# A change to a kernel

A Trainium2 kernel in raw Bass. Each change is traced through the code before it is run; then its result is given, and at the end why.

## The inputs

From the reference program:

~~~python
D_MODEL = 1024
BATCH = 1
SEQ = 256
DEPTH = 1
GDN_HEADS = 4
GDN_HEAD_DIM = 128
MLSTM_HEADS = 4
MLSTM_HEAD_DIM = 128
GDN_W = GDN_HEADS * GDN_HEAD_DIM
MLSTM_W = MLSTM_HEADS * MLSTM_HEAD_DIM
CONV_WIDTH = 4
GDN_CHUNK = 64
MLSTM_CHUNK = 64
PROJ_SIZES = (3 * GDN_W, GDN_W, GDN_HEADS, GDN_HEADS,
              2 * MLSTM_W, MLSTM_W, MLSTM_W, MLSTM_HEADS, MLSTM_HEADS)
PROJ_DIM = sum(PROJ_SIZES)
MEM_TOKENS = 256
XA_HEADS = 4
XA_HEAD_DIM = D_MODEL // XA_HEADS
PEER_HEADS = 8
PEER_N_KEYS = 128
PEER_N_EXPERTS = PEER_N_KEYS * PEER_N_KEYS
PEER_TOPK = 16
PEER_HALF = 128
PEER_QUERY_DIM = 2 * PEER_HALF
PEER_BLOCK = 128
NORM_EPS = 1e-6
DEPTH_2 = 2
N_A_LAYERS = DEPTH_2 // 2
N_B_LAYERS = DEPTH_2 - N_A_LAYERS
DN_ALPHA = (2.0 * DEPTH_2) ** 0.25
DN_BETA = (8.0 * DEPTH_2) ** -0.25
LN_EPS = 1e-5
FFN_DIM = int(math.ceil(8 * D_MODEL / 3 / 256)) * 256
SGU_HIDDEN = 4 * D_MODEL
SGU_HALF = SGU_HIDDEN // 2
SGU_GROUPS = 8
SGU_GROUP_DIM = SGU_HALF // SGU_GROUPS
def setup_inputs(seed=0):
    out = dict(first_inputs(seed))
    for name, value in second_inputs(seed + 1).items():
        if name != "x":
            out[name + "_2"] = value
    return out
def setup_inputs(seed=0):
    import zlib
    import numpy as np
    out = dict(_drawn_inputs(seed))
    spreads = {}
    factors = {'norm_mix_w': 5.847,
     'gdn_norm_w': 8.0,
     'mlstm_i_bias': 23.307,
     'mlstm_norm_w': 54.413,
     'norm_xa_w': 8.0,
     'norm_mem_w': 8.0,
     'norm_ffn_w': 64.0,
     'norm_final_w': 24.575,
     'rel_table_2': 3.962,
     'sgu_ln_g_2': 8.0,
     'sgu_ln_b_2': 51.489,
     'sgu_b_s_2': 4.709,
     'cmp_b1_2': 24.497}
    for name, (base, spread) in spreads.items():
        noise = np.random.default_rng([zlib.crc32(name.encode()), seed]).standard_normal(out[name].shape)
        drawn = base * np.exp(spread * noise) if base else spread * noise
        out[name] = jnp.asarray(drawn.astype(out[name].dtype))
    for name, factor in factors.items():
        out[name] = (out[name] * factor).astype(out[name].dtype)
    return out
~~~

## The kernel

This version passes the check below. Parts that the changes do not touch are left out, as marked.

~~~python
from contextlib import ExitStack, contextmanager
import numpy as np
import concourse.bass as bass
from concourse import mybir
F32 = mybir.dt.float32
U32 = mybir.dt.uint32
F32R = mybir.dt.float32r
ALU = mybir.AluOpType
ACT = mybir.ActivationFunctionType
AX_X = mybir.AxisListType.X
P = 128
D = 1024
SEQ = 256
TILES = SEQ // P
DC = D // P
COLS = 256
SLOT = DC * COLS
RING = 3
BUFFERS = 3
# ... lines 20 to 23 left out
HD = 128
CHUNK = 64
NCHUNK = SEQ // CHUNK
GW = HEADS * HD
# ... lines 28 to 30 left out
KEYS = 128
# ... lines 32 to 81 left out
class Signals:
    def __init__(self, nc, ctx, size):
        self.pools = [[ctx.enter_context(nc.semaphore(f"stage_{'even' if n == 0 else 'odd'}_{m}"))
                       for m in range(size)] for n in range(2)]
        self.stage = 0
        self.taken = 0
    def new(self):
        self.taken += 1
        return self.pools[self.stage % 2][self.taken - 1]
    def next_stage(self):
        self.stage += 1
        self.taken = 0
# ... lines 94 to 97 left out
class Weights:
    def __init__(self, ring, loaded, used):
        self.ring, self.loaded, self.used = ring, loaded, used
        self.segments = []
        self.count = 0
        self.issued = 0
        self.taken = 0
        self.hold = 1 << 30
# ... lines 106 to 113 left out
    def slot(self, g):
        return self.ring[:, g % RING, :]
# ... lines 116 to 128 left out
    def issue(self, sp, end):
        end = min(end, self.count)
        while self.issued < end:
            g = self.issued
            start, units, sources = [s for s in self.segments if s[0] <= g][-1]
            per = len(sources)
            body = RING // per
            u, k = divmod(g - start, per)
            last = min(start + units * per, end)
            turns = (last - g) // RING
            if k == 0 and per == RING and turns >= 3 and g >= RING:
                with sp.Fori(0, turns) as i:
                    for b in range(body):
                        for kk in range(per):
                            at = g + b * per + kk
                            self._one(sp, at, sources[kk], u + b + body * i, at // RING + i)
                self.issued += turns * RING
            else:
                self._one(sp, g, sources[k], u, g // RING)
                self.issued += 1
class Split:
    def __init__(self, k, ctx, name, shape):
        self.hi = k.sb(ctx, name + "_hi", shape, F32R)
        self.lo = k.sb(ctx, name + "_lo", shape, F32R)
    def at(self, *index):
        return self.hi[index], self.lo[index]
class Splitter:
    def __init__(self, k, ctx, g0, buffers=BUFFERS):
        self.k, self.g0, self.buffers = k, g0, buffers
        self.parts = k.split_parts
        if self.parts is None:
            self.parts = k.sb(ctx, "split_slots", [P, buffers, 2, SLOT], F32R)
        self.begun = 1 if k.begun == g0 else 0
        self.before = k.before
        self.high_done = k.sig.new()
        self.eaten = k.sig.new()
    def buffer(self, n):
        return (self.g0 + n) % self.buffers
    def high(self, act, n, i=0, per=0):
# ... lines 168 to 170 left out
        act.wait_ge(self.k.w.loaded[g % RING], 16 * (g // RING + per // RING * i + 1))
        if n >= self.buffers:
            act.wait_ge(self.eaten, n - self.buffers + 1 + per * i)
        elif self.before:
            act.wait_ge(*self.before.splits_eaten)
        for half in range(2):
            p = slice(half * SLOT // 2, (half + 1) * SLOT // 2)
            act.activation(self.parts[:, b, 0, p], self.k.w.slot(g)[:, p], ACT.Copy).then_inc(self.high_done, 1)
    def low(self, dve, n, i=0, per=0):
        if n < self.begun:
            return
        g, b = self.g0 + n, self.buffer(n)
        for half in range(2):
            p = slice(half * SLOT // 2, (half + 1) * SLOT // 2)
            dve.wait_ge(self.high_done, 2 * (n - self.begun) + half + 1 + 2 * per * i)
            ins = dve.tensor_tensor(self.parts[:, b, 1, p], self.k.w.slot(g)[:, p], self.parts[:, b, 0, p].bitcast(F32),
                                    ALU.subtract)
        ins.then_inc(self.k.w.used[g % RING], 1)
    def ready(self, pe, n, i=0, per=0):
        g = self.g0 + n
        pe.wait_ge(self.k.w.used[g % RING], g // RING + per // RING * i + 1)
    def panel(self, n):
        return [self.parts[:, self.buffer(n), q, :].rearrange("p (c n) -> p c n", c=DC) for q in range(2)]
    def rows(self, n):
        return [self.parts[:, self.buffer(n), q, :].rearrange("p (r n) -> p r n", r=2) for q in range(2)]
# ... lines 196 to 203 stand in the diff
    def highs(self, act):
        for half in range(2):
            self.high(act, half)
    def lows(self, dve):
        for half in range(2):
# ... lines 209 to 221 stand in the diff
    def __init__(self, splits_eaten, highed=None, written=None, banks_read=(), parts=None, turn=None):
        self.splits_eaten, self.highed, self.written, self.banks_read = splits_eaten, highed, written, banks_read
        self.parts, self.turn = parts, turn
        self.waited = 0
    def rows_high(self, pe):
        for signal, value in self.banks_read:
            pe.wait_ge(signal, value)
        if self.highed:
            pe.wait_ge(*self.highed)
    def rows_low(self, pe):
        if self.written:
            pe.wait_ge(*self.written)
    def part(self, pe, m, i):
        if m == 0 and i == 0:
            for signal, value in self.banks_read:
                pe.wait_ge(signal, value)
        value = self.parts(m, i)
        if value > self.waited:
            self.waited = value
            pe.wait_ge(self.written[0], value)
def high_first(pe, before, out, operands, x_on_right):
    started = []
    def banks():
# ... lines 245 to 288 left out
def passes(pe, out, left, right, start, stop):
    (lh, ll), (rh, rl) = left, right
    pe.matmul(out, lh, rh, start=start, stop=False)
    pe.matmul(out, lh, rl, start=False, stop=False)
    return pe.matmul(out, ll, rh, start=False, stop=stop)
def split_high(act, dst, src, scale=1.0):
    return act.activation(dst, src, ACT.Copy, scale=scale)
def split_low(dve, dst, src, hi, scale=1.0):
    return dve.scalar_tensor_tensor(dst, src, scale, hi.bitcast(F32), ALU.mult, ALU.subtract)
class Program:
    def __init__(self, nc, ctx, a):
        self.nc, self.ctx, self.a = nc, ctx, a
        self.names = {}
        self.split_parts = None
        self.begun = None
        self.open = None
        self.before = None
        self.gains_free = None
        self.sig = Signals(nc, ctx, 68)
        ring = self.sb(ctx, "ring", [P, RING, SLOT])
        loaded = [ctx.enter_context(nc.semaphore(f"slot_loaded_{r}")) for r in range(RING)]
        used = [ctx.enter_context(nc.semaphore(f"slot_used_{r}")) for r in range(RING)]
        self.w = Weights(ring, loaded, used)
        self.x = self.sb(ctx, "x_natural", [P, TILES, D])
        self.xT = Split(self, ctx, "x_transposed", [P, DC, SEQ])
        self.ident = self.sb(ctx, "ident", [P, P])
# ... lines 315 to 320 stand in the diff
        self.bias_spread = ctx.enter_context(nc.semaphore("bias_spread"))
        self.table_landed = ctx.enter_context(nc.semaphore("bias_table_landed"))
        self.masks_landed = ctx.enter_context(nc.semaphore("masks_landed"))
        self.boot = ctx.enter_context(nc.semaphore("booted"))
        self.psum = ctx.enter_context(nc.psum_tensor("banks", [P, 8, 512], F32))
    def sb(self, ctx, name, shape, dt=F32):
        self.names[name] = self.names.get(name, 0) + 1
        if self.names[name] > 1:
# ... lines 329 to 337 stand in the diff
    def joined_stages(self):
        self.sig.next_stage()
        with self.nc.Block() as block:
            self.open, self.before = block, None
            @block.gpsimd
# ... lines 343 to 354 left out
    def stream(self, sp):
        self.w.issue(sp, min(self.w.taken + RING, self.w.hold))
# ... lines 357 to 362 left out
def use_slot(pe, k, g, turn=None):
    pe.wait_ge(k.w.loaded[g % RING], 16 * ((g // RING if turn is None else turn) + 1))
def used_slot(engine, k, g, turn=None):
    engine.wait_ge(k.w.used[g % RING], (g // RING if turn is None else turn) + 1)
def linker(engine, step):
    count = [0]
    def link(ins):
        count[0] += 1
        ins.then_inc(step, 1)
        engine.wait_ge(step, count[0])
    return link
# ... lines 374 to 377 left out
class Begun:
    def __init__(self, k):
        self.x_landed = [k.sig.new() for _ in range(TILES)]
        self.ident_landed, self.gain_landed, self.cols_landed, self.ones_landed, self.zeroed = (k.sig.new() for _ in range(5))
        self.high, self.written = (k.sig.new() for _ in range(2))
def begin_program(k, begun, gain, bias, padded):
# ... lines 384 to 386 left out
    def _(sp):
        for i in range(TILES):
            sp.dma_start(k.x[:, i, :], a["x"][0][i * P:(i + 1) * P, :]).then_inc(begun.x_landed[i], 16)
        sp.dma_start(gain, a["norm_mix_w"].partition_broadcast(P).rearrange("p a d -> p (a d)")).then_inc(begun.gain_landed, 16)
        k.w.issue(sp, RING)
        sp.dma_start(k.cols[:, :], a["parameter_columns"]).then_inc(begun.cols_landed, 16)
        sp.dma_start(k.ones[:, :], consts[:, C_ONES, :]).then_inc(begun.ones_landed, 16)
    @block.scalar
    def _(act):
        act.dma_start(k.ident[:, :], consts[:, C_IDENT, :]).then_inc(begun.ident_landed, 16)
    @block.vector
    def _(dve):
        dve.memset(k.eps[:, 0:1], EPS).then_inc(k.boot, 1)
        dve.memset(k.eps[:, 1:2], LN_EPS).then_inc(k.boot, 1)
        dve.memset(padded[:, :, 0:3], 0.0).then_inc(begun.zeroed, 1)
        dve.memset(bias.table[32:33, :], NEG).then_inc(begun.zeroed, 1)
COL_MIX, COL_XA, COL_MEM, COL_FFN, COL_CONV, COL_B1 = 0, 8, 16, 24, 32, 112
def turn_chunks(pe, k, src, tile, ready, first=0, normed=None, own=range(8)):
    for c in own:
        if normed is not None and c % 4 == 0:
            pe.wait_ge(normed, 2 * tile + c // 4 + 1)
        ins = pe.transpose(k.psum[:, first + 2 * tile + c // 4, c % 4 * P:(c % 4 + 1) * P], src[:, c * P:(c + 1) * P],
# ... lines 409 to 417 stand in the diff
    warm = k.sb(ctx, "unused_root", [P, 1])
    squared, rooted, recip, normed, banks = (k.sig.new() for _ in range(5))
    highs, lows = split_turned(k, 4, k.xT, banks, begun.high, begun.written)
    begin = Beginning(k)
    @block.scalar
    def _(act):
        act.wait_ge(k.boot, 2)
        act.activation(warm[:, :], k.eps[:, 0:1], ACT.Sqrt)
        for i in range(TILES):
            act.wait_ge(begun.x_landed[i], 16)
            act.activation(xn[:, i, :], k.x[:, i, :], ACT.Square, accum_out=stat[:, 0, i:i + 1]).then_inc(squared, 1)
            act.wait_ge(squared, i + 1)
            act.activation(stat[:, 1, i:i + 1], stat[:, 0, i:i + 1], ACT.Sqrt, bias=k.eps[:, 0:1], scale=1.0 / D
                           ).then_inc(rooted, 1)
        highs(act, 0, 2)
        begin.highs(act)
        highs(act, 2, 4)
    @block.vector
    def _(dve):
        for i in range(TILES):
            dve.wait_ge(rooted, i + 1)
            dve.reciprocal(stat[:, 2, i:i + 1], stat[:, 1, i:i + 1]).then_inc(recip, 1)
            if i == 0:
                dve.wait_ge(begun.gain_landed, 16)
            dve.wait_ge(recip, i + 1)
            for n in range(2):
                own = slice(n * D // 2, (n + 1) * D // 2)
                dve.scalar_tensor_tensor(xn[:, i, own], k.x[:, i, own], stat[:, 2, i:i + 1], gain[:, own],
                                         ALU.mult, ALU.mult).then_inc(normed, 1)
# ... lines 447 to 458 left out
def split_turned(k, first, dst, banks, high, written):
    def highs(act, at=0, end=4):
        for b in range(at, end):
            act.wait_ge(banks, b + 1)
            split_high(act, dst.hi[bank_part(b)], bank4(k, first + b)).then_inc(high, 1)
    def lows(dve, at=0, end=4):
        for b in range(at, end):
            dve.wait_ge(high, b + 1)
            split_low(dve, dst.lo[bank_part(b)], bank4(k, first + b), dst.hi[bank_part(b)]).then_inc(written, 1)
    return highs, lows
def split_banks(k, first, dst, banks, high, written):
    def highs(act):
        for b in range(4):
            act.wait_ge(banks, b + 1)
            split_high(act, dst.hi[:, 2 * b:2 * b + 2, :], bank2(k, first + b)).then_inc(high, 1)
    def lows(dve):
        for b in range(4):
            dve.wait_ge(high, b + 1)
            split_low(dve, dst.lo[:, 2 * b:2 * b + 2, :], bank2(k, first + b), dst.hi[:, 2 * b:2 * b + 2, :]
                      ).then_inc(written, 1)
# ... lines 479 to 481 left out
def panels(k, items, small=None, along=None):
# ... lines 483 to 485 left out
    with ExitStack() as ctx, k.stage() as block:
        split = Splitter(k, ctx, g0)
        act_read, dve_read, narrow_landed, narrow_high, narrow_low, narrow_done = (k.sig.new() for _ in range(6))
        read = ((act_read, len(by_act) + (1 if small else 0)), (dve_read, len(by_dve)))
# ... lines 490 to 534 left out
        def _(act):
# ... lines 536 to 545 left out
            for m in range(len(items)):
                if m + BUFFERS < len(items):
                    split.high(act, m + BUFFERS)
                if m in by_act:
                    func, scale = items[m][3], items[m][4]
# ... lines 551 to 622 left out
        own = slice(i * P, (i + 1) * P)
        for half in range(2):
# ... lines 625 to 632 left out
        added = k.sig.new()
# ... lines 634 to 661 left out
        sq = k.sb(ctx, "qk_squares", [P, 8, SEQ])
# ... lines 663 to 672 left out
        tapped, shaped, squared, sums, rooted, inverted, normed, scaled, gates_landed, expd, logs, cums, turned, copied, gstep = \
# ... lines 674 to 932 left out
        diag, low, up, rowexp, A, Y, W, X = (mats(n) for n in
            ("gc_diagonal", "decay_low", "decay_up", "row_exp", "A", "AtW", "inv_T", "inv"))
# ... lines 935 to 937 left out
        vs, ps, acts, pools, picked, multiplied, squared, Ys, updated = (k.sig.new() for _ in range(9))
# ... lines 939 to 1110 left out
        gain = k.sb(ctx, "head_gains", [P, HD + GW])
        vs, ps, acts, pools, landed, gained, panel_done, panel_read = (k.sig.new() for _ in range(8))
# ... lines 1113 to 1116 left out
        read, squares, gates = (s.go, s.mh), (diag, work), (s.z, s.mo)
# ... lines 1118 to 1122 left out
        def quad(bank, p=slice(0, P)):
            return k.psum[p, bank, :].rearrange("p (h d) -> p h d", h=HEADS)
        def two(bank, p=slice(0, P)):
# ... lines 1126 to 1234 left out
            def low(f):
                split.low(dve, f)
# ... lines 1237 to 1442 left out
def mixer_output(k, s, dst, gains):
    with ExitStack() as ctx, k.stage() as block:
        banks, high, written = (k.sig.new() for _ in range(3))
        gains_landed = k.sig.new()
        highs, lows = split_turned(k, 4, dst, banks, high, written)
        begin = Beginning(k)
# ... lines 1449 to 1470 left out
        k.before = Before((written, 4), (high, 4), (written, 4), parts=lambda m, i: 2 * i + m // 2 + 1)
    return gains_landed, 32
class PositionBias:
    def __init__(self, k, ctx):
        self.table = k.sb(ctx, "relative_table", [33, NH])
        self.onehot = k.sb(ctx, "bucket_onehot", [33, DISTS])
        self.rows = k.sb(ctx, "bias_by_distance", [NH, DISTS])
class MixerState:
    def __init__(self, k, ctx):
        def sb(name, shape):
            return k.sb(ctx, name, shape)
# ... lines 1482 to 1513 left out
def attend_memory(k, qT, kT, v):
    DH = D // HEADS
    scale = DH ** -0.5
    with ExitStack() as ctx, k.stage() as block:
# ... lines 1518 to 1520 left out
        scored, maxed, negated, expd, recip, scaled, turned, copied, mixed, high, written = (k.sig.new() for _ in range(11))
        highs, lows = split_banks(k, 4, k.xT, mixed, high, written)
        begin, before = Beginning(k), k.before
# ... lines 1524 to 1527 left out
        def _(pe):
# ... lines 1529 to 1543 left out
            for h in range(HEADS):
                pe.wait_ge(copied, h + 1)
                for half in range(2):
                    for m in range(2):
                        lo = h * DH + half * P
# ... lines 1549 to 1552 left out
        def _(dve):
# ... lines 1554 to 1558 left out
            for h in range(HEADS):
                dve.wait_ge(expd, 2 * (h + 1))
                dve.reciprocal(c[:, 3, 2 * h:2 * h + 2], c[:, 2, 2 * h:2 * h + 2]).then_inc(recip, 1)
                dve.wait_ge(recip, h + 1)
# ... lines 1563 to 1567 left out
        def _(act):
            act.wait_ge(*before.splits_eaten)
            begin.highs(act)
            for e in range(PAIRS):
                h, i = e // 2, e % 2
                act.wait_ge(negated, h + 1)
                act.activation(prob[:, e, :], k.psum[:, h, i * SEQ:(i + 1) * SEQ], ACT.Exp, bias=c[:, 1, e:e + 1],
                               scale=scale, accum_out=c[:, 2, e:e + 1]).then_inc(expd, 1)
            for h in range(HEADS):
                act.wait_ge(turned, h + 1)
                act.activation(probT[:, h, :, :], bank2(k, 4 + h), ACT.Copy).then_inc(copied, 1)
            highs(act)
        k.idle_pool(block)
        k.before = Before((written, 4), (high, 4), (written, 4), parts=lambda m, i: m + 1)
# ... lines 1582 to 1584 left out
def peer(k):
    with ExitStack() as ctx:
        room = ExpertRoom(k, ctx)
        k.split_parts = room.splits
        k.w.hold = k.w.taken + PEER_HEADS
        pick_and_run_experts(k, room)
        k.split_parts = None
    k.w.hold = 1 << 30
class ExpertRoom:
    def __init__(self, k, ctx):
        with ExitStack() as early:
# ... lines 1596 to 1601 stand in the diff
    def __init__(self, k, ctx):
        def sb(name, *shape, dt=F32):
            return k.sb(ctx, name, [P, *shape], dt)
        self.qT = sb("peer_q_T", HALVES, SEQ)
        self.keysT = sb("sub_keys_T", HALVES, KEYS)
        self.score = sb("key_scores", PEER_HEADS, 4, KEYS)
        self.rest = sb("scores_without_top", 4, KEYS)
        self.top = sb("top_scores", PEER_HEADS, 4, TOPK)
        self.topi = sb("top_keys_int", PEER_HEADS, 4, TOPK, dt=U32)
        self.topf = sb("top_keys", PEER_HEADS, 4, TOPK)
        self.cand = sb("candidates", TILES, TOPK, TOPK)
        self.crest = sb("candidates_without_top", TILES, TOPK * TOPK)
        self.best = sb("best", TILES, PEER_HEADS, TOPK)
        self.pos = sb("best_position", PEER_HEADS, TILES, TOPK, dt=U32)
        self.ab = sb("position_parts_int", TILES, 2, TOPK, dt=U32)
        self.abf = sb("position_parts", TILES, 2, TOPK)
        self.hit = [sb(f"position_hits_{b}", 4, TOPK, TOPK) for b in range(2)]
        self.picked = sb("picked_row_and_column", 4, PICKS)
        self.gate = sb("picked_gates", TILES, PICKS)
        self.col = sb("gate_sums", 2, TILES * PEER_HEADS)
class ExpertTiles:
    def __init__(self, k, ctx, g0):
        self.k, self.g0 = k, g0
        self.tables = [k.a["peer_u"], k.a["peer_v"][0].rearrange("(i j) d -> j i d", j=KEYS)]
        self.sixths = k.w.ring[:, :, :].rearrange("p r (f n) -> p (r f) n", f=2)
        self.hi = k.sb(ctx, "expert_hi", [P, 2, D], F32R)
        self.lo = k.sb(ctx, "expert_lo", [P, 2, D], F32R)
        self.high_done, self.low_done, self.eaten = (k.sig.new() for _ in range(3))
        self.first = 2 * ((g0 + PEER_HEADS) % RING)
# ... lines 1631 to 1634 left out
    def halves(self, n, half):
        own = slice(half * D // 2, (half + 1) * D // 2)
        return self.hi[:, n % 2, own], self.lo[:, n % 2, own]
# ... lines 1638 to 1645 left out
    def high(self, act, n, half):
        if half == 0:
            act.wait_ge(self.k.expert_landed[n % 6], 16 * (n // 6 + 1))
        if n >= 2:
            act.wait_ge(self.eaten, 2 * (n - 2) + half + 1)
        split_high(act, self.halves(n, half)[0], self.landing(n, half)).then_inc(self.high_done, 1)
    def low(self, dve, n, half):
        dve.wait_ge(self.high_done, 2 * n + half + 1)
        hi, lo = self.halves(n, half)
        split_low(dve, lo, self.landing(n, half), hi).then_inc(self.low_done, 1)
DEPTH = 47
FILL_FROM = 2
SLOT_LOWS = {(0, 1): 4, (1, 0): 5, (1, 7): 6, (1, 14): 7}
# ... lines 1659 to 1661 left out
LAST_SCATTER = KEYS - 4
# ... lines 1663 to 1667 left out
def pick_and_run_experts(k, room):
    g0 = k.w.take(PEER_HEADS)
    with ExitStack() as ctx, k.stage() as block:
        split = Splitter(k, ctx, g0)
        r = room.picks
        tiles = ExpertTiles(k, ctx, g0)
        acts = room.acts
        numbers = k.sb(ctx, "key_numbers", [P, KEYS])
        picksT = k.sb(ctx, "picks_T", [P, 3, SEQ])
        gelu = k.sb(ctx, "gelu", [P, 2, SEQ])
        with ExitStack() as early:
# ... lines 1679 to 1684 stand in the diff
        @block.sync
        def _(sp):
            sp.dma_start(numbers[:, :], k.a["constants"][:, C_IOTA * P:(C_IOTA + 1) * P]).then_inc(numbered, 16)
            sp.dma_start(r.keysT[:, :, :], k.a["peer_sub_keys"].rearrange("d (m n) -> d m n", n=KEYS)).then_inc(landed, 16)
# ... lines 1689 to 1694 stand in the diff
        def _(pe):
            def panel(m):
                if m >= 4:
                    pe.wait_ge(q_copied, m - 3)
                split.ready(pe, m)
                wh, wl = split.panel(m)
                for j in range(2):
                    own = slice(j * P, (j + 1) * P)
                    for c in range(DC):
                        ins = passes(pe, k.psum[:, m % 4, j * SEQ:(j + 1) * SEQ], (wh[:, c, own], wl[:, c, own]),
                                     k.xT.at(slice(0, P), c), c == 0, c == DC - 1)
                ins.then_inc(split.eaten, 1)
# ... lines 1707 to 1716 left out
            def u_products(m):
                if m >= 2:
                    pe.wait_ge(gelus, m - 1)
                for half in range(2):
                    pe.wait_ge(tiles.low_done, 2 * m + half + 1)
                    hi, lo = (part.rearrange("p (c n) -> p c n", c=DC // 2) for part in tiles.halves(m, half))
# ... lines 1723 to 1726 left out
                    ins.then_inc(tiles.eaten, 1)
            def turn_picks():
                pe.wait_ge(reduced, PEER_HEADS)
                for i in range(TILES):
                    for s in range(2):
                        at = (2 * s + i) * P
                        ins = pe.transpose(k.psum[:, 4, at:at + P], r.picked[:, 2 * i + s, :], k.ident[:, :])
                ins.then_inc(turned, 1)
                pe.wait_ge(vs, 5)
                for i in range(TILES):
                    ins = pe.transpose(k.psum[:, 5, i * P:(i + 1) * P], r.gate[:, i, :], k.ident[:, :])
                ins.then_inc(turned, 1)
            def scatter(g):
                pe.wait_ge(onehots, (GROUP + 1) * (g + 1))
                if g >= 4:
                    pe.wait_ge(multiplied, g - 3)
                for q in range(GROUP):
# ... lines 1744 to 1749 stand in the diff
                    pe.wait_ge(multiplied, GROUPS)
# ... lines 1751 to 1761 stand in the diff
            pe.wait_ge(landed, 16)
            for h in range(PEER_HEADS):
                scores(h)
                if h + 2 < PEER_HEADS:
                    panel(h + 2)
            for m in range(KEYS):
                u_products(m)
                if m == DEPTH + 1:
# ... lines 1770 to 1777 stand in the diff
                split.finished(act, m)
                act.activation(r.qT[:, 2 * m:2 * m + 2, :], bank2(k, m % 4), ACT.Copy).then_inc(q_copied, 1)
            def scores(h):
                act.wait_ge(scored, h + 1)
                act.activation(r.score[:, h, :, :], k.psum[:, 4 + h % 2, :].rearrange("p (a n) -> p a n", a=4),
                               ACT.Copy).then_inc(score_copied, 1)
            def activate(m):
                act.wait_ge(tiles.eaten, 2 * m + 2)
# ... lines 1786 to 1790 left out
                if seen < SEQ:
                    ins = act.activation(acts[:, m, seen:], product(m)[:, seen:], ACT.Gelu)
                ins.then_inc(gelus, 1)
            def place(g, done):
                act.wait_ge(made, g + 1)
                src = k.psum[:, g % 4, :].rearrange("p (q m) -> p m q", q=GROUP)
                act.activation(acts[:, done:, GROUP * g:GROUP * (g + 1)], src[:, done:, :], ACT.Copy).then_inc(placed, 1)
            def weights_high(m):
                if m >= 4:
                    act.wait_ge(tiles.eaten, 2 * KEYS + 2 * (m - 4) + 2)
                split_high(act, weighted[:, m % 4, 0, :], acts[:, m, :]).then_inc(w_high, 1)
# ... lines 1802 to 1813 left out
            for m in range(KEYS):
                tiles.high(act, m + 2, 0)
                activate(m)
                tiles.high(act, m + 2, 1)
                if m == DEPTH - 2:
                    act.wait_ge(vs, 2)
                    act.activation(r.gate[:, :, :].rearrange("p i n -> p (i n)"),
                                   r.best[:, :, :, :].rearrange("p i h n -> p (i h n)"), ACT.Exp).then_inc(expd, 1)
                if m == DEPTH + 1:
                    act.wait_ge(turned, 1)
                    act.activation(picksT[:, 0:2, :], bank2(k, 4), ACT.Copy).then_inc(copied, 1)
# ... lines 1825 to 1827 left out
            act.wait_ge(gated, KEYS - 1 - FIRST_SCATTER)
            for m in range(2):
                weights_high(m)
            for m in range(KEYS):
                if m + 2 < KEYS:
# ... lines 1833 to 1838 stand in the diff
            for h in range(PEER_HEADS):
                pool.wait_ge(hits, h + 1)
                part = r.hit[h % 2][:, :, :, :]
                pool.tensor_tensor(part, part, r.topf[:, h, :, :].unsqueeze(2).broadcast_to([P, 4, TOPK, TOPK]),
                                   ALU.mult).then_inc(chosen, 1)
        @block.vector
        def _(dve):
            done = [0]
            lows = [0]
            def fill(upto):
                if lows[0] < upto:
                    tiles.low(dve, lows[0] // 2, lows[0] % 2)
                    lows[0] += 1
# ... lines 1852 to 1926 left out
            for h in range(PEER_HEADS):
                most = 0 if h < FILL_FROM else 4 + per_head * (h - FILL_FROM)
                pauses = [0]
                def between():
                    slot = SLOT_LOWS.get((h, pauses[0]))
# ... lines 1932 to 1959 left out
            for m in range(FIRST_SCATTER, KEYS):
# ... lines 1961 to 1968 left out
                    multiply(g, m + 1)
            for m in range(2):
                weights_low(m)
            for m in range(KEYS):
                if m + 2 < KEYS:
# ... lines 1974 to 2022 stand in the diff
    sp.dma_start(gains[:, 1, :], k.a["ln_b_2"][layer, n].partition_broadcast(P)).then_inc(landed, 16)
class PostNorm:
    def __init__(self, k, ctx, split, gains, which, slots, final=False, squares=None, last=False):
        self.last = last
        self.k, self.split, self.gains, self.which, self.slots = k, split, gains, which, slots
        self.sq = k.sb(ctx, "centred_squares", [P, TILES, D]) if squares is None else squares
        self.stat = k.sb(ctx, "norm_stats", [P, 6, TILES])
        (self.gains_landed, self.tile_done, self.summed, self.negated, self.squared, self.rooted, self.recip, self.gained,
         self.normed, self.banks, self.highed, self.written) = (k.sig.new() for _ in range(12))
        self.begin = None if final else Beginning(k)
        self.gains_free = k.gains_free
        self.free = slots - BUFFERS
        self.halves = [slice(n * D // 2, (n + 1) * D // 2) for n in range(2)]
# ... lines 2036 to 2039 left out
    def store(self, sp):
        k = self.k
        sp.wait_ge(self.gains_landed, 32)
        if not self.begin:
            for i in range(TILES):
                sp.wait_ge(self.normed, 2 * i + 2)
                sp.dma_start(k.a["out"][0][i * P:(i + 1) * P, :], k.x[:, i, :]).then_inc(k.stored, 16)
            sp.wait_ge(k.stored, 16 * TILES)
    def low(self, dve, b):
        dst = self.k.xT
        dve.wait_ge(self.highed, b + 1)
        split_low(dve, dst.lo[bank_part(b)], bank4(self.k, 4 + b), dst.hi[bank_part(b)]).then_inc(self.written, 1)
    def high(self, act, b):
        act.wait_ge(self.banks, b + 1)
        split_high(act, self.k.xT.hi[bank_part(b)], bank4(self.k, 4 + b)).then_inc(self.highed, 1)
    def vector(self, dve):
        k, gains, stat = self.k, self.gains, self.stat
# ... lines 2057 to 2059 left out
        for i in range(TILES):
            x = k.x[:, i, :]
            dve.wait_ge(self.tile_done, i + 1)
            dve.scalar_tensor_tensor(x, x, DN_ALPHA, accumulated(k, i), ALU.mult, ALU.add,
                                     accum_out=stat[:, 0, i:i + 1]).then_inc(self.summed, 1)
# ... lines 2065 to 2079 left out
    def scalar(self, act):
        k, stat = self.k, self.stat
# ... lines 2082 to 2085 left out
        for i in range(TILES):
# ... lines 2087 to 2090 left out
            act.activation(self.sq[:, i, :], k.x[:, i, :], ACT.Square, bias=stat[:, 1, i:i + 1],
                           accum_out=stat[:, 2, i:i + 1]).then_inc(self.squared, 1)
            act.wait_ge(self.squared, i + 1)
            act.activation(stat[:, 3, i:i + 1], stat[:, 2, i:i + 1], ACT.Sqrt, bias=k.eps[:, 1:2],
                           scale=1.0 / D).then_inc(self.rooted, 1)
# ... lines 2096 to 2098 left out
    def ends(self):
        self.k.before = Before((self.tile_done, TILES), (self.highed, 4), (self.written, 4), ((self.written, 1),),
                               turn=self.turn_last)
        self.k.gains_free = self.normed
    def turn_last(self, pe, chunks):
        turn_chunks(pe, self.k, self.k.x[:, 1, :], 1, self.banks, 4, self.normed, chunks)
# ... lines 2105 to 2116 left out
    own = slice(i * P, (i + 1) * P)
    for half in range(2):
        cols = slice(half * 512, (half + 1) * 512)
        ins = passes(pe, k.psum[:, 2 * i + half, :], (aT[0][:, own], aT[1][:, own]), (w[0][:, cols], w[1][:, cols]),
                     start, stop)
# ... lines 2122 to 2165 left out
class RmsNorm:
    def __init__(self, k, ctx, split, gain, gain_landed, slots, begin):
        self.k, self.split, self.gain, self.gain_landed = k, split, gain, gain_landed
        self.xn = k.sb(ctx, "normed_rows", [P, TILES, D])
        self.stat = k.sb(ctx, "row_stats", [P, 3, TILES])
        self.warm = k.sb(ctx, "unused_root", [P, 1])
        (self.tile_done, self.added, self.squared, self.rooted, self.recip, self.normed, self.banks, self.highed,
         self.written) = (k.sig.new() for _ in range(9))
        self.begin = Beginning(k) if begin else None
        self.free = slots - BUFFERS
    def low(self, dve, b):
        dst = self.k.xT
        dve.wait_ge(self.highed, b + 1)
        split_low(dve, dst.lo[bank_part(b)], bank4(self.k, 4 + b), dst.hi[bank_part(b)]).then_inc(self.written, 1)
# ... lines 2180 to 2182 left out
    def vector(self, dve):
        k, stat = self.k, self.stat
# ... lines 2185 to 2187 left out
        def scale(i):
# ... lines 2189 to 2205 left out
    def scalar(self, act):
        k, stat = self.k, self.stat
        def squares(i):
# ... lines 2209 to 2222 left out
    def turn_last(self, pe, chunks):
        turn_chunks(pe, self.k, self.xn[:, 1, :], 1, self.banks, 4, self.normed, chunks)
# ... lines 2225 to 2233 left out
    def ends(self):
        self.k.before = Before((self.tile_done, TILES), (self.highed, 4), (self.written, 4), ((self.written, 1),),
                               turn=self.turn_last)
# ... lines 2237 to 2288 left out
        silus, gated, highs, lows = (k.sig.new() for _ in range(4))
# ... lines 2290 to 2395 left out
            def low(u, i):
                dve.wait_ge(highs, u + 1 + TURN * i)
                split_low(dve, hidden.lo[:, u % 2, :, :], act_out[:, u % 2, :, :], hidden.hi[:, u % 2, :, :]).then_inc(lows, 1)
# ... lines 2399 to 2415 left out
GATED = SGU_HALF // COLS
# ... lines 2417 to 2431 left out
        parts = k.sb(ctx, "sgu_part_stats", [P, TILES, GATED, 6])
        stat = k.sb(ctx, "sgu_stats", [P, TILES, 4])
# ... lines 2434 to 2620 left out
    def __init__(self, k, ctx):
        self.k_sel = k.sb(ctx, "k_sel_T", [P, KVG, SEQ])
        self.k_win = k.sb(ctx, "k_win_T", [P, KVG, SEQ])
        self.v_sel = k.sb(ctx, "v_sel", [P, TILES, KVG * HDIM])
        self.v_win = k.sb(ctx, "v_win", [P, TILES, KVG * HDIM])
        self.k_cmp = k.sb(ctx, "k_cmp_T", [P, KVG, 16])
        self.v_cmp = k.sb(ctx, "v_cmp", [16, KVG, HDIM])
        self.bias = k.sb(ctx, "position_bias", [P, NH, BIAS_W])
class CompressEnd:
    def __init__(self, k, ctx, s):
        self.k, self.s = k, s
        self.sums = k.sb(ctx, "cmp_hidden_sums", [KVG * NCMP, 2, COLS])
        self.hid = k.sb(ctx, "cmp_hidden", [P, 2, 2, KVG * NCMP])
        self.w2 = k.sb(ctx, "cmp_w2", [P, 2, 2, HDIM])
        self.half = [slice(0, HDIM), slice(HDIM, P)]
# ... lines 2636 to 2685 left out
        landed, panel_read, paired, blocked, summed, copied = (k.sig.new() for _ in range(6))
        half = [slice(0, HDIM), slice(HDIM, P)]
# ... lines 2688 to 2772 left out
        k.before = Before((split.eaten, SLOTS_KV), banks_read=((panel_read, SLOTS_KV), (summed, 2), (copied, 16)))
# ... lines 2774 to 2779 left out
def query_and_attend(k, s, qT, gates):
# ... lines 2781 to 2783 left out
    with ExitStack() as ctx, k.stage() as block:
# ... lines 2785 to 2800 left out
        landed, scored, biased, negmax, expd, vs, weighed, turned, copied, outs, high, written = \
            (k.sig.new() for _ in range(12))
        begin = Beginning(k)
# ... lines 2804 to 2812 left out
        def queries(pe, m, halves=range(2)):
# ... lines 2814 to 2853 left out
        def turn(pe, h):
# ... lines 2855 to 3008 left out
        def _(act):
            def exps(q):
                b = q % 3
                for i, scored_of, done in ((1, second, 1), (0, first, 2)):
                    act.wait_ge(negmax, 3 * q + done)
                    for hh in range(2):
                        for branch in range(2):
                            act.activation(scored_of[b][:, hh, branch, :], scored_of[b][:, hh, branch, :], ACT.Exp,
                                           bias=c[b][:, 0, hh, i, branch + 1:branch + 2],
                                           accum_out=c[b][:, 1, hh, i, branch + 1:branch + 2])
                act.wait_ge(negmax, 3 * q + 3)
                for hh in range(2):
                    for i in range(TILES):
                        ins = act.activation(cs[b][:, hh, i, 0:NCMP], cs[b][:, hh, i, 0:NCMP], ACT.Exp,
                                             bias=c[b][:, 0, hh, i, 0:1])
                ins.then_inc(expd, 1)
            def copy(h):
# ... lines 3026 to 3032 left out
                act.activation(cT[b][0:NCMP, :], k.psum[0:NCMP, 5, B:2 * B], ACT.Copy).then_inc(copied, 1)
            def output(j):
                act.wait_ge(outs, j + 1)
                split_high(act, k.xT.hi[:, j, :], k.psum[:, 6 + j % 2, 0:SEQ]).then_inc(high, 1)
            def queries_out(m):
                split.finished(act, m)
                act.activation(qT[:, 2 * m:2 * m + 2, :], bank2(k, 7), ACT.Copy, scale=HDIM ** -0.5).then_inc(odd_read, 1)
# ... lines 3040 to 3043 left out
            split_high(act, narrows.hi[:, :, :], narrow[:, :, :]).then_inc(narrow_high, 1)
# ... lines 3045 to 3047 left out
            for n in range(NH // 2 + 3):
# ... lines 3049 to 3053 left out
                if n == 0:
                    queries_out(1)
                    act.wait_ge(gates_turned, 1)
                    act.activation(gates[:, :, :], k.psum[:, 5, SEQ:SEQ + TILES * WIDTH].rearrange("p (i n) -> p i n", i=TILES),
                                   ACT.Copy).then_inc(narrow_read, 1)
                if n == 3:
                    queries_out(3)
                if n == NH // 2:
                    begin.highs(act)
                if n >= 3:
                    output(n - 3)
        k.idle_pool(block)
        k.before = Before((written, NH // 2), (high, NH // 2), (written, NH // 2), ((copied, 3 * NH),),
# ... lines 3067 to 3074 stand in the diff
            spatial_gating(k, gains)
        s = SharedKV(k, ctx)
        with ExitStack() as inner, k.joined_stages():
            end = CompressEnd(k, inner, s)
            swiglu(k, gains, 2)
            shared_kv(k, s, end)
# ... lines 3081 to 3130 left out
def mixer_and_memory(k):
    with ExitStack() as ctx:
        s = MixerState(k, ctx)
        with ExitStack() as core:
            bias = PositionBias(k, core)
            memT = Split(k, core, "memory_T", [P, DC, SEQ])
            with ExitStack() as inner:
# ... lines 3138 to 3140 left out
                gain, xn = rows[:, 0:D], rows[:, D:3 * D].rearrange("p (i d) -> p i d", i=TILES)
# ... lines 3142 to 3150 left out
        with ExitStack() as inner:
# ... lines 3152 to 3154 left out
            with k.joined_stages():
                landed = mixer_output(k, s, k.xT, gains)
# ... lines 3157 to 3198 left out
~~~

## The check

Each version is built for the chip and then run in the instruction-level simulator with its race detector on. The run must end, and the outputs must be finite and agree with the reference within bounds. A version can fail by a data race, a semaphore race, a deadlock, NaN or inf, wrong values, a read of memory that it has not written, or a refusal by the build. The simulator fills memory that was never written with NaN and refuses most reads of bytes that still belong to an earlier tile.

## Change 1, to the kernel above

~~~diff
--- before.py
+++ after.py
@@ -196,8 +196,8 @@
     def finished(self, engine, n, i=0, per=0):
         engine.wait_ge(self.eaten, n + 1 + per * i)
 class Beginning:
-    def __init__(self, k):
-        self.k, self.g = k, k.w.taken
+    def __init__(self, k, parts=None):
+        self.k, self.g, self.parts = k, k.w.taken, parts
         self.b = self.g % BUFFERS
         k.begun = self.g
         self.high_done = k.sig.new()
@@ -209,13 +209,15 @@
             self.low(dve, half)
     def high(self, act, half):
         k, p = self.k, slice(half * SLOT // 2, (half + 1) * SLOT // 2)
+        parts = k.split_parts if self.parts is None else self.parts
         act.wait_ge(k.w.loaded[self.g % RING], 16 * (self.g // RING + 1))
-        act.activation(k.split_parts[:, self.b, 0, p], k.w.slot(self.g)[:, p], ACT.Copy).then_inc(self.high_done, 1)
+        act.activation(parts[:, self.b, 0, p], k.w.slot(self.g)[:, p], ACT.Copy).then_inc(self.high_done, 1)
     def low(self, dve, half):
         k, p = self.k, slice(half * SLOT // 2, (half + 1) * SLOT // 2)
+        parts = k.split_parts if self.parts is None else self.parts
         dve.wait_ge(self.high_done, half + 1)
-        ins = dve.tensor_tensor(k.split_parts[:, self.b, 1, p], k.w.slot(self.g)[:, p],
-                                k.split_parts[:, self.b, 0, p].bitcast(F32), ALU.subtract)
+        ins = dve.tensor_tensor(parts[:, self.b, 1, p], k.w.slot(self.g)[:, p], parts[:, self.b, 0, p].bitcast(F32),
+                                ALU.subtract)
         if half == 1:
             ins.then_inc(k.w.used[self.g % RING], 1)
 class Before:
@@ -315,6 +317,7 @@
         self.ones = self.sb(ctx, "ones", [P, P])
         self.cols = self.sb(ctx, "parameter_columns", [P, NCOLS])
         self.eps = self.sb(ctx, "epsilons", [P, 2])
+        self.final_stat = self.sb(ctx, "final_stats", [P, 4, TILES])
         self.stored = ctx.enter_context(nc.semaphore("output_stored"))
         self.expert_landed = [ctx.enter_context(nc.semaphore(f"expert_rows_landed_{n}")) for n in range(6)]
         self.bias_stored = ctx.enter_context(nc.semaphore("bias_rows_stored"))
@@ -329,9 +332,11 @@
             name = f"{name}_{self.names[name]}"
         return ctx.enter_context(self.nc.sbuf_tensor(name, shape, dt))
     @contextmanager
-    def lasting_splits(self):
+    def lasting_splits(self, written=None):
         with ExitStack() as ctx:
             self.split_parts = self.sb(ctx, "split_slots", [P, BUFFERS, 2, SLOT], F32R)
+            if written is not None:
+                self.split_parts = written
             yield
             self.split_parts = None
     @contextmanager
@@ -409,9 +414,9 @@
                            k.ident[:, :])
         if c % 4 == 3:
             ins.then_inc(ready, 1)
-def stand_in(pe, k, n):
+def stand_in(pe, k, n, bank=1):
     for _ in range(n):
-        pe.matmul(k.psum[:, 1, 0:P], k.ident[:, :], k.ones[:, :], start=True, stop=True)
+        pe.matmul(k.psum[:, bank, 0:P], k.ident[:, :], k.ones[:, :], start=True, stop=True)
 def first_norm(k, ctx, begun, xn, gain):
     block = k.open
     stat = k.sb(ctx, "row_stats", [P, 3, TILES])
@@ -1596,6 +1601,11 @@
             self.splits = k.sb(early, "split_slots", [P, BUFFERS, 2, SLOT], F32R)
             k.sb(early, "first_blocks", [P, PICKS_AT * SEQ - 2 * BUFFERS * SLOT])
             self.picks = PickRoom(k, early)
+        with ExitStack() as late:
+            self.next_splits = k.sb(late, "split_slots", [P, BUFFERS, 2, SLOT], F32R)
+            k.sb(late, "norm_gain_bias", [P, 2, D])
+            self.final_gain = k.sb(late, "final_gain", [P, D])
+        k.next_splits, k.next_gain = self.next_splits, self.final_gain
         self.acts = k.sb(ctx, "expert_weights", [P, KEYS, SEQ])
 PICKS_AT = 60
 class PickRoom:
@@ -1679,6 +1689,8 @@
             rows, cols = (k.sb(early, name, [P, 2, GROUP, P]) for name in ("row_onehot", "column_onehot"))
         weighted = k.sb(ctx, "weighted_split", [P, 4, 2, SEQ], F32R)
         assert PICKS_AT > FIRST_SCATTER + 2
+        begin = Beginning(k, room.next_splits)
+        gain_landed, squared = (k.sig.new() for _ in range(2))
         (landed, numbered, q_copied, scored, score_copied, found, hits, chosen, reduced, vs, expd, turned, copied,
          gelus, gated, onehots, made, placed, multiplied, w_high, w_low, v_done, added) = (k.sig.new() for _ in range(23))
         STEPS = 35
@@ -1689,6 +1701,13 @@
             k.stream(sp)
             for n in range(2 * KEYS):
                 tiles.load(sp, n)
+            sp.wait_ge(w_low, KEYS)
+            sp.dma_start(room.final_gain[:, :], k.a["norm_final_w"].partition_broadcast(P)).then_inc(gain_landed, 16)
+            sp.wait_ge(tiles.low_done, 2 * (2 * KEYS - 2))
+            k.w.issue(sp, begin.g + 1)
+            sp.wait_ge(tiles.low_done, 2 * 2 * KEYS)
+            k.w.issue(sp, begin.g + RING)
+            sp.wait_ge(gain_landed, 16)
         def product(m):
             return k.psum[:, 6 + m % 2, 0:SEQ]
         @block.tensor
@@ -1744,6 +1763,11 @@
                     ins = pe.matmul(k.psum[:, g % 4, q * P:(q + 1) * P], rows[:, g % 2, q, :], cols[:, g % 2, q, :],
                                     start=True, stop=True)
                 ins.then_inc(made, 1)
+            def v_tile(m, half, i):
+                hi, lo = tiles.halves(KEYS + m, half)
+                own = slice(i * P, (i + 1) * P)
+                return passes(pe, k.psum[:, 2 * i + half, :], (weighted[:, m % 4, 0, own], weighted[:, m % 4, 1, own]),
+                              (hi, lo), m == 0, m == KEYS - 1)
             def v_products(m):
                 n = KEYS + m
                 if m == 0:
@@ -1751,11 +1775,8 @@
                 pe.wait_ge(w_low, m + 1)
                 for half in range(2):
                     pe.wait_ge(tiles.low_done, 2 * n + half + 1)
-                    hi, lo = tiles.halves(n, half)
                     for i in range(TILES):
-                        own = slice(i * P, (i + 1) * P)
-                        ins = passes(pe, k.psum[:, 2 * i + half, :], (weighted[:, m % 4, 0, own], weighted[:, m % 4, 1, own]),
-                                     (hi, lo), m == 0, m == KEYS - 1)
+                        ins = v_tile(m, half, i)
                     ins.then_inc(tiles.eaten, 1)
             panel(0)
             panel(1)
@@ -1770,8 +1791,16 @@
                     turn_picks()
                 for g in scattered_after(m):
                     scatter(g)
-            for m in range(KEYS):
+            for m in range(KEYS - 2):
                 v_products(m)
+            for i in range(TILES):
+                for m in (KEYS - 2, KEYS - 1):
+                    pe.wait_ge(w_low, m + 1)
+                    for half in range(2):
+                        pe.wait_ge(tiles.low_done, 2 * (KEYS + m) + half + 1)
+                        ins = v_tile(m, half, i)
+                ins.then_inc(v_done, 1)
+            stand_in(pe, k, 10, 7)
         @block.scalar
         def _(act):
             def queries(m):
@@ -1833,6 +1862,15 @@
                     weights_high(m + 2)
                     for half in range(2):
                         tiles.high(act, KEYS + m + 2, half)
+                if m == KEYS // 2:
+                    act.activation(k.final_stat[:, 3, 0:1], k.eps[:, 0:1], ACT.Sqrt)
+            act.wait_ge(w_low, KEYS)
+            begin.highs(act)
+            act.wait_ge(added, 1)
+            act.activation(acts[:, 0:D // SEQ, :].rearrange("p m n -> p (m n)"), k.x[:, 0, :], ACT.Square,
+                           accum_out=k.final_stat[:, 0, 0:1]).then_inc(squared, 1)
+            act.wait_ge(squared, 1)
+            act.activation(k.final_stat[:, 1, 0:1], k.final_stat[:, 0, 0:1], ACT.Sqrt, bias=k.eps[:, 0:1], scale=1.0 / D)
         @block.gpsimd
         def _(pool):
             k.sig.clear_other(pool)
@@ -1974,49 +2012,51 @@
                     weights_low(m + 2)
                     for half in range(2):
                         tiles.low(dve, KEYS + m + 2, half)
-            dve.wait_ge(tiles.eaten, 4 * KEYS)
             for t in range(TILES):
+                begin.low(dve, t)
+                dve.wait_ge(v_done, t + 1)
                 dve.tensor_tensor(k.x[:, t, :], accumulated(k, t), k.x[:, t, :], ALU.add).then_inc(added, 1)
 def final_norm(k):
     with ExitStack() as ctx, k.stage() as block:
-        gain = k.sb(ctx, "final_gain", [P, D])
-        sq = k.sb(ctx, "final_squares", [P, TILES, D])
-        stat = k.sb(ctx, "final_stats", [P, 3, TILES])
+        k.sb(ctx, "final_gain_place", [P, D])
+        gain = k.next_gain
+        sq = k.sb(ctx, "final_squares", [P, D])
+        stat = k.final_stat
         banks, high, written, normed = (k.sig.new() for _ in range(4))
         highs, lows = split_turned(k, 4, k.xT, banks, high, written)
-        begin = Beginning(k)
-        landed, squares, rooted, vs = (k.sig.new() for _ in range(4))
+        squared, rooted, recip = (k.sig.new() for _ in range(3))
         @block.sync
         def _(sp):
-            sp.dma_start(gain[:, :], k.a["norm_final_w"].partition_broadcast(P)).then_inc(landed, 16)
             k.stream(sp)
+        def turn_last(pe, chunks):
+            turn_chunks(pe, k, k.x[:, 1, :], 1, banks, 4, normed, chunks)
         @block.tensor
         def _(pe):
-            for i in range(TILES):
-                turn_chunks(pe, k, k.x[:, i, :], i, banks, 4, normed)
+            stand_in(pe, k, 6)
+            turn_chunks(pe, k, k.x[:, 0, :], 0, banks, 4, normed)
+            stand_in(pe, k, 4)
+            pe.wait_ge(rooted, 1)
+            stand_in(pe, k, 4)
         @block.scalar
         def _(act):
-            for i in range(TILES):
-                act.activation(sq[:, i, :], k.x[:, i, :], ACT.Square, accum_out=stat[:, 0, i:i + 1]).then_inc(squares, 1)
-            act.wait_ge(squares, TILES)
-            act.activation(stat[:, 1, :], stat[:, 0, :], ACT.Sqrt, bias=k.eps[:, 0:1], scale=1.0 / D).then_inc(rooted, 1)
-            begin.highs(act)
+            act.activation(sq[:, :], k.x[:, 1, :], ACT.Square, accum_out=stat[:, 0, 1:2]).then_inc(squared, 1)
+            act.wait_ge(squared, 1)
+            act.activation(stat[:, 1, 1:2], stat[:, 0, 1:2], ACT.Sqrt, bias=k.eps[:, 0:1], scale=1.0 / D).then_inc(rooted, 1)
             highs(act)
         @block.vector
         def _(dve):
-            link = linker(dve, vs)
-            dve.wait_ge(rooted, 1)
-            link(dve.reciprocal(stat[:, 2, :], stat[:, 1, :]))
-            dve.wait_ge(landed, 16)
             for i in range(TILES):
+                if i == 1:
+                    dve.wait_ge(rooted, 1)
+                dve.reciprocal(stat[:, 2, i:i + 1], stat[:, 1, i:i + 1]).then_inc(recip, 1)
+                dve.wait_ge(recip, i + 1)
                 for n in range(2):
                     part = k.x[:, i, n * D // 2:(n + 1) * D // 2]
                     dve.scalar_tensor_tensor(part, part, stat[:, 2, i:i + 1], gain[:, n * D // 2:(n + 1) * D // 2],
                                              ALU.mult, ALU.mult).then_inc(normed, 1)
-            begin.lows(dve)
             lows(dve)
         k.idle_pool(block)
-        k.before = Before((written, 4), (high, 4), (written, 4), ((written, 1),))
+        k.before = Before((high, 4), (high, 4), (written, 4), ((written, 1),), turn=turn_last)
 def load_gains(k, sp, gains, landed, which):
     layer, n = divmod(which, 3)
     sp.dma_start(gains[:, 0, :], k.a["ln_g_2"][layer, n].partition_broadcast(P)).then_inc(landed, 16)
@@ -3067,8 +3107,8 @@
                           parts=lambda m, i: 2 * m + 2)
 def second_block(k):
     with ExitStack() as ctx:
+        ctx.enter_context(k.lasting_splits(k.next_splits))
         gains = k.sb(ctx, "norm_gain_bias", [P, 2, D])
-        ctx.enter_context(k.lasting_splits())
         with k.joined_stages():
             final_norm(k)
             swiglu(k, gains, 0)
~~~

### Trace

1. The diff, in order.
- `Beginning` takes optional `parts`. `high` and `low` write that tensor.
- `Program` gains `final_stat` [P, 4, 2]. `lasting_splits(written)` substitutes an older handle.
- `stand_in` takes a bank.
- `ExpertRoom` lays out `next_splits`, a placeholder and `final_gain`, frees them, then allocates `acts`.
- The expert stage adds `begin`, `gain_landed`, `squared`. SP adds the gain DMA and ring loads.
- PE defers the last two V tiles, adds `v_done`, and runs 10 stand-ins in bank 7.
- ACT adds a table-warming Sqrt, `begin.highs`, and tile 0's Square and Sqrt. DVE adds `begin.low` and waits `v_done` in place of `eaten`.
- `final_norm` handles tile 0 from ready statistics and leaves tile 1's transposes to `turn_last`. `Before` changes its first signal.
- `second_block` allocates splits before gains.

2. Aliases. `next_splits` holds 3*2*2048 = 12288 floats, the placeholder 2048, `final_gain` 1024. They share the base of `acts`, whose blocks hold 256 floats: splits cover blocks 0..47, placeholder 48..55, gain 56..59. Are weights still being read when these are written? SP does `sp.wait_ge(w_low, KEYS)` before the gain DMA and ACT has the same wait before `begin.highs`. The 128th `w_low` is the last `weights_low`, and it follows the matching `w_high`. Both readers of every block are done.

3. The Square writes `acts[:, 0:D // SEQ, :]`, blocks 0..3, floats 0..1023. Does that destroy the begun panel? Buffer b begins at float 4096*b, so only b = 0 would collide. `begin.g` is `g0 + 8`. The takes before `g0` are left out. The reference widths give 4096/256 = 16 projection panels, 4 output slots, and 4 each for the memory queries, keys, values and output: 36. Then g = 44 and b = 2, floats 8192..12287. This count is inferred from shapes, but it puts the scratch clear of the panel.

4. Ring reuse. `tiles.first = 2*((g0+8) % 3)`, which is the first sixth of the begun slot. Tile n lands in sixth (first+n)%6: tiles 252 and 253 in first and first+1, tiles 254 and 255 in first+2 and first+3. SP waits `low_done` 2*(256-2) = 508, so tile 253's last low is done, and lows follow highs. `issue(begin.g + 1)` then overwrites only that slot. At 512 all tiles are read and the other two slots load. `hold` had stopped issue at g0+8 = begin.g, so counting resumes there.

5. Does PE leave `eaten` short? Tiles through n = 253 give 2*254 = 508. The last `tiles.high`, n = 255, half 1, needs 2*253+2 = 508. The last `weights_high`, m = 127, needs 256+246+2 = 504. The only 512 wait was the removed DVE one.

6. Both deferred tiles must be resident together. Tiles 254 and 255 sit in `hi`/`lo` buffers 0 and 1, and weights 126 and 127 in `weighted` slots 2 and 3. Nothing later replaces them. For i = 0 PE waits `w_low` 127 and 128, `low_done` 509..512, accumulates into banks 0 and 1, then increments `v_done`. For i = 1 it uses banks 2 and 3. Each bank still has one `start` at m = 0 and its stop at 127. The Trainium skill's PSUM page says a start clears bits bank-wide, and there is none here mid-group.

7. Collision? DVE reads banks 0 and 1 at `v_done` 1 while PE writes 2 and 3, then 7. Banks 2 and 3 are read at `v_done` 2. ACT or DVE reads of bank 7 belong to u-product 127. They lie behind `gated`, which ACT awaits before any `w_high`, hence before `w_low`. The stand-ins cannot overlap them.

8. Cycle check: `begin.highs` needs `loaded`, which needs SP past `low_done` 508 and `w_low` 128. Both come from the DVE loop before `begin.low`. DVE half 0 needs `high_done` 1, and ACT then waits `added` 1, after both highs. DVE half 1 needs `high_done` 2, already given. The chain runs forward. `used` is incremented once, with half 1.

9. ACT's Square of x tile 0 waits `added` 1, while DVE then writes only tile 1. Sqrt waits `squared` 1. Its result has no increment and is read in the next stage. The final DVE `added` of tile 1 was likewise consumed across that boundary, so both hang on the Block end, whose code is not printed. Everything is within SBUF, legal for ACT.

10. `final_norm`. Tile 0: reciprocal, wait `recip` 1, two halves, `normed` 1 and 2. Tile 1: ACT reads x[1], and DVE waits `rooted` 1 before overwriting it. PE's stand-ins write bank 1, not transpose banks 4..7. The gain DMA is confirmed by `sp.wait_ge(gain_landed, 16)` in the prior stage.

11. Does the gain survive? `second_block` now lays out splits, `norm_gain_bias`, then `final_gain_place`, matching `late` if the bases agree. Both start above the Program tensors as far as printed. Loading `norm_gain_bias` touches blocks 48..55 only, and `sq` follows the gain.

12. Handover. `highs(act)` needs `banks` 3 and 4, now produced by `turn_last` in swiglu. The consumer of `turn` is left out, but `PostNorm.ends` and `RmsNorm.ends` hand over the same shape. `turn_chunks` there waits `normed` 3 and 4. Panel 0 is already begun, so PE need not have ACT's next split for it. `splits_eaten` became (high, 4). High 4 implies banks 4 and normed 4, so all gain and `sq` accesses have ended; nobody in this stage reads split slots. `written` still guards low rows.

13. Does swiglu find its panel? `Splitter` takes `k.split_parts`, set to `written`, and `k.begun == g0` holds since no slots were taken in between. The handle covers the same bytes that swiglu's panel 0 reads.

14. Space in bytes: ring 24576, x 8192, xT 16384, ident and ones 1024, columns about 480, eps 32, `final_stat` 32: 50720. `acts` 131072, tiles 16384, numbers 512, picksT 3072, gelu 2048, weighted 8192. Total 212000 against about 212,800. The new 32 bytes fit. Signals in this stage: 2+3+1+2+23 plus a few unseen, below 68.

15. Weighing. No printed line gives a certain failure. The riskiest access is the Square scratch over `next_splits`, cleared by b = 2; next come the base agreement of the gain and the unseen consumer of `turn`. The waits on `w_low`, `low_done` and `v_done` have exact counts. The forecast is that this version passes.

Verdict before the run: it passes the check (chance of passing: 79 in 100).

### Result

The version passed the check. It also gave the right result on a Trainium2 chip.

## Why change 1 passed

A near version read memory that it had not written, or went out of bounds:

~~~text
RuntimeError: Attempt to read data for sbuf tensor final_gain_2 (id: 126) accessed memory that's potentially conflicting with
  - final_gain (line 333, 
~~~

From that version to this one:

~~~diff
--- before.py
+++ after.py
@@ -333,7 +333,9 @@
         return ctx.enter_context(self.nc.sbuf_tensor(name, shape, dt))
     @contextmanager
-    def lasting_splits(self):
+    def lasting_splits(self, written=None):
         with ExitStack() as ctx:
             self.split_parts = self.sb(ctx, "split_slots", [P, BUFFERS, 2, SLOT], F32R)
+            if written is not None:
+                self.split_parts = written
             yield
             self.split_parts = None
@@ -1604,4 +1606,5 @@
             k.sb(late, "norm_gain_bias", [P, 2, D])
             self.final_gain = k.sb(late, "final_gain", [P, D])
+        k.next_splits, k.next_gain = self.next_splits, self.final_gain
         self.acts = k.sb(ctx, "expert_weights", [P, KEYS, SEQ])
 PICKS_AT = 60
@@ -2016,5 +2019,6 @@
 def final_norm(k):
     with ExitStack() as ctx, k.stage() as block:
-        gain = k.sb(ctx, "final_gain", [P, D])
+        k.sb(ctx, "final_gain_place", [P, D])
+        gain = k.next_gain
         sq = k.sb(ctx, "final_squares", [P, D])
         stat = k.final_stat
@@ -2053,5 +2057,5 @@
             lows(dve)
         k.idle_pool(block)
-        k.before = Before((high, 4), (high, 4), (written, 4), turn=turn_last)
+        k.before = Before((high, 4), (high, 4), (written, 4), ((written, 1),), turn=turn_last)
 def load_gains(k, sp, gains, landed, which):
     layer, n = divmod(which, 3)
@@ -3104,5 +3108,5 @@
 def second_block(k):
     with ExitStack() as ctx:
-        ctx.enter_context(k.lasting_splits())
+        ctx.enter_context(k.lasting_splits(k.next_splits))
         gains = k.sb(ctx, "norm_gain_bias", [P, 2, D])
         with k.joined_stages():
~~~

The place most easily broken is data written in the expert stage and read in the next block after its space has been allocated again. There the gain is loaded by `sp.dma_start(room.final_gain[:, :], ...)`, and panel bytes are written through `room.next_splits`.

The near version had `gain = k.sb(ctx, "final_gain", [P, D])` in `final_norm`, a second tensor that `sb` names `final_gain_2`. The message says a read of `final_gain_2` touched memory potentially conflicting with `final_gain`. The reading instruction is not named; it is likely the `scalar_tensor_tensor` that takes `gain`. The rule comes from the check: most reads under a new tile of bytes that still belong to an earlier one are refused.

This version keeps the old handle: `gain = k.next_gain`, with `final_gain_place` only holding the space. `lasting_splits(k.next_splits)` does the same for the begun panel, since `self.split_parts = written` replaces the fresh tensor. The near version would likely have been refused there too; its run stopped at the gain. The remaining difference, `((written, 1),)` in `Before`, is a wait that PE makes before it writes banks and has no part in the reported message.

Handles alone do not protect bytes. The placeholders repeat the order splits, `norm_gain_bias`, gain. SP's gain DMA and ACT's `begin.highs` first wait for `w_low` at `KEYS`, after the last reads of `acts`; DVE's `begin.low` follows its own last `weights_low` and waits for `high_done`. Whether the near version gives right values on the chip was not run.

The trace in hindsight. Steps 2, 11 and 13 decided it: the aliased blocks, the matching layout and the handle in `split_parts`. They treat ownership as a matter of equal addresses. That a fresh tensor over the same bytes would be refused, the near version's fault, is never said.

The counts 508, 504, 509..512 and 212000 bytes recount.

Step 3 infers b = 2 from shapes. Step 7 leans on `gated`, whose increments are left out; step 9 on the unseen Block end; step 12 on the unseen consumer of `turn`; step 14 on a guessed size of `cols` and on 32 bytes for `eps`, whose data is 8 bytes. The pass leaves no failure from the base agreement, `turn` or space under the check, and the chip run gave the right result.

To carry over. When a change writes data early into space that a later scope allocates again, check both that the layout repeats the same addresses and that every read uses the handle that wrote the bytes, with the new allocation only holding the place.
